# Decode-side attention rescheduled: key preparation moved into the preceding FFN, rope tables and value cache moved to the raw weight buffers, sample scores and values split into smaller jobs, and a separate lag for the value products

A Trainium2 kernel in Tile, reviewed for correctness before it was run.

## The reference

~~~python
import jax, jax.numpy as jnp
from jax import lax
import numpy as np
D_MODEL = 1024
BATCH = 1
SEQ = 512
DEPTH = 2
DEC_BATCH = 8
DEC_SEQ = 1
PAST_LEN = 2048
PAGE_SIZE = 128
N_A_LAYERS = DEPTH // 2
N_B_LAYERS = DEPTH - N_A_LAYERS
POOL_WINDOWS = (2, 4, 8, 16)
N_POOL_GROUPS = len(POOL_WINDOWS)
POOL_GROUP = D_MODEL // N_POOL_GROUPS
POOL_BUF = max(POOL_WINDOWS) - 1
HEAD_DIM = 64
N_HEADS = D_MODEL // HEAD_DIM
N_KV_HEADS = 4
GROUP = N_HEADS // N_KV_HEADS
KV_DIM = N_KV_HEADS * HEAD_DIM
WINDOW = 128
BLOCK = WINDOW
ROT_DIM = HEAD_DIM // 4
ROPE_THETA = 500000.0
D_FF = 2816
EPS = 1e-5
kernel_name = 'yoco_pool_swa_sink_macaron_step'
def _rmsnorm(x, g):
    xf = x.astype(jnp.float32)
    y = xf * lax.rsqrt(jnp.mean(xf * xf, axis=-1, keepdims=True) + EPS)
    return (y * g.astype(jnp.float32)).astype(x.dtype)
def _swiglu(x, wg, wu, wd):
    return (jax.nn.silu(x @ wg) * (x @ wu)) @ wd
def _rope(x, pos):
    half = ROT_DIM // 2
    inv = jnp.power(ROPE_THETA, -jnp.arange(half, dtype=jnp.float32) * (2.0 / ROT_DIM))
    ang = pos.astype(jnp.float32)[:, None] * inv[None, :]
    shp = (1, ang.shape[0]) + (1,) * (x.ndim - 3) + (half,)
    cos = jnp.cos(ang).reshape(shp)
    sin = jnp.sin(ang).reshape(shp)
    xf = x.astype(jnp.float32)
    x1 = xf[..., :half]
    x2 = xf[..., half:ROT_DIM]
    out = jnp.concatenate([x1 * cos - x2 * sin, x2 * cos + x1 * sin, xf[..., ROT_DIM:]], axis=-1)
    return out.astype(x.dtype)
def _pool_mixer(u, buf, pos0, w_pool, scale):
    B, T, D = u.shape
    ext_raw = jnp.concatenate([buf.astype(u.dtype), u], axis=1)
    ext = ext_raw.astype(jnp.float32)
    cs = jnp.concatenate([jnp.zeros((B, 1, D), jnp.float32), jnp.cumsum(ext, axis=1)], axis=1)
    end = cs[:, POOL_BUF + 1:POOL_BUF + 1 + T]
    pos = pos0 + jnp.arange(T)
    means = []
    for gi, w in enumerate(POOL_WINDOWS):
        c0, c1 = gi * POOL_GROUP, (gi + 1) * POOL_GROUP
        start = cs[:, POOL_BUF + 1 - w:POOL_BUF + 1 - w + T, c0:c1]
        cnt = jnp.minimum(w, pos + 1).astype(jnp.float32)[None, :, None]
        means.append((end[..., c0:c1] - start) / cnt)
    pooled = jnp.concatenate(means, axis=-1)
    diff = (pooled - u.astype(jnp.float32)).reshape(B, T, N_POOL_GROUPS, POOL_GROUP)
    mixed = jnp.einsum('btgc,gcd->btgd', diff, w_pool.astype(jnp.float32)).reshape(B, T, D)
    out = (mixed * scale.astype(jnp.float32)).astype(u.dtype)
    return out, ext_raw[:, -POOL_BUF:]
def _sink_attention(q, k, v, mask, sinks):
    s = jnp.einsum('bnqkgd,bnskd->bnkgqs', q.astype(jnp.float32), k.astype(jnp.float32)) * (HEAD_DIM ** -0.5)
    s = jnp.where(mask[None, :, None, None], s, -jnp.inf)
    sink = sinks.astype(jnp.float32).reshape(1, 1, N_KV_HEADS, GROUP, 1, 1)
    m = jnp.maximum(jnp.max(s, axis=-1, keepdims=True), sink)
    p = jnp.exp(s - m)
    denom = jnp.sum(p, axis=-1, keepdims=True) + jnp.exp(sink - m)
    return jnp.einsum('bnkgqs,bnskd->bnqkgd', p / denom, v.astype(jnp.float32))
def _window_attention(q, kk, vv, wb, pos0, sinks):
    B, T = q.shape[0], q.shape[1]
    qpos = pos0 + jnp.arange(T)
    kpos = pos0 - wb + jnp.arange(wb + T)
    if T % BLOCK == 0 and wb == BLOCK:
        nb = T // BLOCK
        qb = q.reshape(B, nb, BLOCK, N_KV_HEADS, GROUP, HEAD_DIM)
        kb = jnp.concatenate([kk[:, :T].reshape(B, nb, BLOCK, N_KV_HEADS, HEAD_DIM),
                              kk[:, wb:].reshape(B, nb, BLOCK, N_KV_HEADS, HEAD_DIM)], axis=2)
        vb = jnp.concatenate([vv[:, :T].reshape(B, nb, BLOCK, N_KV_HEADS, HEAD_DIM),
                              vv[:, wb:].reshape(B, nb, BLOCK, N_KV_HEADS, HEAD_DIM)], axis=2)
        qp = qpos.reshape(nb, BLOCK)
        kp = jnp.concatenate([kpos[:T].reshape(nb, BLOCK), kpos[wb:].reshape(nb, BLOCK)], axis=1)
    else:
        qb, kb, vb = q[:, None], kk[:, None], vv[:, None]
        qp, kp = qpos[None], kpos[None]
    d = qp[:, :, None] - kp[:, None, :]
    mask = (d >= 0) & (d < WINDOW) & (kp[:, None, :] >= 0)
    o = _sink_attention(qb, kb, vb, mask, sinks)
    return o.reshape(B, T, N_HEADS * HEAD_DIM).astype(q.dtype)
def _trunk(x, pos0, pool_bufs, k_buf, v_buf, norm_g, ffn_w_gate, ffn_w_up, ffn_w_down, pool_w,
           pool_scale, kv_norm_g, w_kv, w_q, w_o, attn_sinks, final_norm_g):
    B, T, _ = x.shape
    pos = pos0 + jnp.arange(T)
    wb = k_buf.shape[1]
    new_pool = []
    kk = vv = None
    for l in range(DEPTH):
        if l == N_A_LAYERS:
            kv = _rmsnorm(x, kv_norm_g) @ w_kv
            k_new = _rope(kv[..., :KV_DIM].reshape(B, T, N_KV_HEADS, HEAD_DIM), pos)
            v_new = kv[..., KV_DIM:].reshape(B, T, N_KV_HEADS, HEAD_DIM)
            kk = jnp.concatenate([k_buf.astype(k_new.dtype), k_new], axis=1)
            vv = jnp.concatenate([v_buf.astype(v_new.dtype), v_new], axis=1)
        x = x + 0.5 * _swiglu(_rmsnorm(x, norm_g[l, 0]), ffn_w_gate[l, 0], ffn_w_up[l, 0], ffn_w_down[l, 0])
        h = _rmsnorm(x, norm_g[l, 1])
        if l < N_A_LAYERS:
            out, nbuf = _pool_mixer(h, pool_bufs[l], pos0, pool_w[l], pool_scale[l])
            new_pool.append(nbuf)
        else:
            j = l - N_A_LAYERS
            q = _rope((h @ w_q[j]).reshape(B, T, N_KV_HEADS, GROUP, HEAD_DIM), pos)
            out = _window_attention(q, kk, vv, wb, pos0, attn_sinks[j]) @ w_o[j]
        x = x + out
        x = x + 0.5 * _swiglu(_rmsnorm(x, norm_g[l, 2]), ffn_w_gate[l, 1], ffn_w_up[l, 1], ffn_w_down[l, 1])
    y = _rmsnorm(x, final_norm_g)
    return y, jnp.stack(new_pool, axis=0), kk[:, -wb:], vv[:, -wb:]
def setup_inputs(seed: int = 0) -> dict:
    key = jax.random.key(seed)
    ks = jax.random.split(key, 20)
    f32 = jnp.float32
    wb = min(WINDOW, PAST_LEN)
    nrm = lambda k, s, sc: jax.random.normal(k, s, f32) * sc
    return {
        'x_prompt': nrm(ks[0], (BATCH, SEQ, D_MODEL), 1.0),
        'x_sample': nrm(ks[1], (DEC_BATCH, DEC_SEQ, D_MODEL), 1.0),
        'state_pool': nrm(ks[2], (N_A_LAYERS, DEC_BATCH, POOL_BUF, D_MODEL), 1.0),
        'cache_k_win': nrm(ks[3], (DEC_BATCH, wb, N_KV_HEADS, HEAD_DIM), 1.0),
        'cache_v_win': nrm(ks[4], (DEC_BATCH, wb, N_KV_HEADS, HEAD_DIM), 1.0),
        'norm_g': 1.0 + nrm(ks[5], (DEPTH, 3, D_MODEL), 0.05),
        'ffn_w_gate': nrm(ks[6], (DEPTH, 2, D_MODEL, D_FF), D_MODEL ** -0.5),
        'ffn_w_up': nrm(ks[7], (DEPTH, 2, D_MODEL, D_FF), D_MODEL ** -0.5),
        'ffn_w_down': nrm(ks[8], (DEPTH, 2, D_FF, D_MODEL), D_FF ** -0.5),
        'pool_w': nrm(ks[9], (N_A_LAYERS, N_POOL_GROUPS, POOL_GROUP, POOL_GROUP), POOL_GROUP ** -0.5),
        'pool_scale': 1.0 + nrm(ks[10], (N_A_LAYERS, D_MODEL), 0.1),
        'kv_norm_g': 1.0 + nrm(ks[11], (D_MODEL,), 0.05),
        'w_kv': nrm(ks[12], (D_MODEL, 2 * KV_DIM), D_MODEL ** -0.5),
        'w_q': nrm(ks[13], (N_B_LAYERS, D_MODEL, N_HEADS * HEAD_DIM), D_MODEL ** -0.5),
        'w_o': nrm(ks[14], (N_B_LAYERS, N_HEADS * HEAD_DIM, D_MODEL), (N_HEADS * HEAD_DIM) ** -0.5),
        'attn_sinks': nrm(ks[15], (N_B_LAYERS, N_HEADS), 0.5),
        'final_norm_g': 1.0 + nrm(ks[16], (D_MODEL,), 0.05),
    }
def reference(x_prompt, x_sample, state_pool, cache_k_win, cache_v_win, norm_g, ffn_w_gate, ffn_w_up,
              ffn_w_down, pool_w, pool_scale, kv_norm_g, w_kv, w_q, w_o, attn_sinks, final_norm_g):
    Bp = x_prompt.shape[0]
    pool0 = jnp.zeros((N_A_LAYERS, Bp, POOL_BUF, D_MODEL), x_prompt.dtype)
    kbuf0 = jnp.zeros((Bp, WINDOW, N_KV_HEADS, HEAD_DIM), x_prompt.dtype)
    y_prompt, pool_prompt, k_win_prompt, v_win_prompt = _trunk(
        x_prompt, 0, pool0, kbuf0, kbuf0, norm_g, ffn_w_gate, ffn_w_up, ffn_w_down, pool_w,
        pool_scale, kv_norm_g, w_kv, w_q, w_o, attn_sinks, final_norm_g)
    y_sample, pool_sample, k_win_sample, v_win_sample = _trunk(
        x_sample, PAST_LEN, state_pool, cache_k_win, cache_v_win, norm_g, ffn_w_gate, ffn_w_up,
        ffn_w_down, pool_w, pool_scale, kv_norm_g, w_kv, w_q, w_o, attn_sinks, final_norm_g)
    return (y_prompt, y_sample, pool_prompt, pool_sample, k_win_prompt, v_win_prompt, k_win_sample, v_win_sample)
_drawn_inputs = setup_inputs
def setup_inputs(seed=0):
    import zlib
    import numpy as np
    out = dict(_drawn_inputs(seed))
    spreads = {}
    factors = {'attn_sinks': 8.0}
    for name, (base, spread) in spreads.items():
        noise = np.random.default_rng([zlib.crc32(name.encode()), seed]).standard_normal(out[name].shape)
        drawn = base * np.exp(spread * noise) if base else spread * noise
        out[name] = __import__('jax').numpy.asarray(drawn.astype(out[name].dtype))
    for name, factor in factors.items():
        out[name] = (out[name] * factor).astype(out[name].dtype)
    return out
~~~

## The kernel before

This version passed the check below.

Parts that the change does not touch are left out, as marked.

~~~python
import math
from contextlib import ExitStack
import numpy as np
import concourse.bass as bass
import concourse.tile as tile
from concourse import mybir
from concourse.masks import make_identity
from concourse._compat import with_exitstack
F32 = mybir.dt.float32
F32R = mybir.dt.float32r
I32 = mybir.dt.int32
AF = mybir.ActivationFunctionType
ALU = mybir.AluOpType
AX = mybir.AxisListType
P = 128
D = 1024
KT = 8
FF = 2816
SP = 512
NS = 8
TOK = SP + NS
TW = TOK + NS
H = TOK // 2
PARTS = (8, 8, 6)
LAG = 2
NPL = (3, 2, 2, 2)
HD = 64
NB = SP // P
WINS = (2, 4, 8, 16)
EPS = 1e-5
PAST = 2048
NEG = -1.0e30
C_MASK = 0
C_COS = C_MASK + 512
C_SIN = C_COS + TOK
C_SEL = C_SIN + TOK
C_AB = C_SEL + 32
C_END = C_AB + 2
B_G = 0
B_S = 512
B_T = 520
B_W = 776
def shape_constants():
# ... lines 44 to 48 left out
    c[:, C_MASK + 256 : C_MASK + 512] = np.where(ok, 0.0, NEG)
    pos = np.concatenate([np.arange(SP), np.full(NS, PAST)]).astype(np.float32)
    inv = np.power(500000.0, -np.arange(8) * (2.0 / 16)).astype(np.float32)
    ang = (inv[:, None] * pos[None, :]).astype(np.float32).astype(np.float64)
    cos, sin = np.cos(ang), np.sin(ang)
    c[:, C_COS : C_COS + TOK] = 1.0
    for h in (0, 64):
        c[h : h + 8, C_COS : C_COS + TOK] = cos
        c[h + 8 : h + 16, C_COS : C_COS + TOK] = cos
        c[h : h + 8, C_SIN : C_SIN + TOK] = -sin
        c[h + 8 : h + 16, C_SIN : C_SIN + TOK] = sin
    for gi, w in enumerate(WINS):
        for b in range(NS):
# ... lines 62 to 69 left out
    for gi, w in enumerate(WINS):
# ... lines 71 to 74 left out
        for b in range(NS):
            band[112 + b, gi, B_S + b] = 1.0 / w - 1.0
            band[120 + b, gi, B_S + b] = 1.0 / w
    return c, band
def rows(raw):
    return raw.rearrange("p k c -> p (k c)").rearrange("p (r k c) -> p r k c", r=2, k=KT)
class Weights:
    def __init__(self, nc, rawp, splp, chunks_ahead, ahead):
        self.nc, self.rawp, self.splp = nc, rawp, splp
        self.ca, self.ahead = chunks_ahead, ahead
        self.chunks, self.items = [], []
        self.nl = self.na = self.ns = self.ng = 0
        self.late = None
    def chunk(self, *dmas):
        self.chunks.append([list(dmas), None, None])
        return len(self.chunks) - 1
    def piece(self, ch, view):
        self.items.append([ch, view, None])
    def last(self):
        if self.late is not None:
            self.piece(*self.late)
            self.late = None
    def load(self, i):
        while self.nl <= min(i, len(self.chunks) - 1):
            self.begin(len(self.chunks[self.nl][0]))
            self.nl += 1
    def begin(self, n):
        c = self.chunks[self.nl]
        if c[1] is None:
            c[1] = self.rawp.tile([P, KT, 256], F32, tag="raw", name=f"raw{self.nl}")
# ... lines 105 to 107 left out
    def add_up(self, i):
        while self.na <= min(i, len(self.chunks) - 1):
            c = self.chunks[self.na]
            if c[2]:
                c[2](c[1])
            self.na += 1
    def sums(self, ch, again):
        G, V, tmp = self.nc.gpsimd, self.nc.vector, {}
        def blk(raw, r, c):
            return rows(raw)[:, r - 1, 4 * c - 4 : 4 * c, :]
        def loaded(raw):
            s1 = self.splp.tile([P, 4, P], F32, tag="S", name="S", bufs=4)
# ... lines 120 to 124 left out
        def s2(raw):
            V.tensor_tensor(blk(raw, 1, 1), blk(raw, 1, 1), tmp[1], op=ALU.add)
            return blk(raw, 1, 1)
        def s4(raw):
            V.tensor_tensor(blk(raw, 1, 2), blk(raw, 1, 2), blk(raw, 1, 1), op=ALU.add)
            return blk(raw, 1, 2)
        self.piece(ch, lambda raw: blk(raw, 1, 1))
        self.piece(ch, lambda raw: tmp[1])
# ... lines 133 to 138 left out
    def _split(self, i):
        nc = self.nc
        while self.ns <= min(i, len(self.items) - 1):
# ... lines 142 to 146 left out
            wh = self.splp.tile([P, 4, P], F32R, tag="wh", name="wh")
            wl = self.splp.tile([P, 4, P], F32R, tag="wl", name="wl")
            dh, dl = wh[:, :n, :], wl[:, :n, :]
            if len(src.shape) == 4:
                dh = dh.rearrange("p k (e d) -> p k e d", e=2)
                dl = dl.rearrange("p k (e d) -> p k e d", e=2)
# ... lines 153 to 159 left out
    def get(self):
        self._split(self.ng)
        w = self.items[self.ng][2]
        self.ng += 1
        return w
    def prefetch(self):
        self._split(self.ng - 1 + self.ahead)
@with_exitstack
def yoco_step(ctx, tc, ins, outs):
# ... lines 169 to 172 left out
    V, S, T = nc.vector, nc.scalar, nc.tensor
    cp = ctx.enter_context(tc.tile_pool(name="cp", bufs=1))
    big = ctx.enter_context(tc.tile_pool(name="big", bufs=8))
    rawp = ctx.enter_context(tc.tile_pool(name="rawp", bufs=3))
    splp = ctx.enter_context(tc.tile_pool(name="splp", bufs=6))
    psp = ctx.enter_context(tc.tile_pool(name="psp", bufs=4, space=bass.MemoryType.PSUM))
    cnt = [0]
    def duo():
        cnt[0] += 1
        return psp.tile([P, 2, 512], F32, tag="ps", name=f"ps{cnt[0]}")
    def ps():
        return duo()[:, 0, :]
    def pair(tags, shape, dtype=F32R):
        return tuple(big.tile(shape, dtype, tag=t, name=t) for t in tags)
    XX, TT, HH = ("xh", "xl"), ("th", "tl"), ("hh", "hl")
    def split(dst, src, scale=None):
        hi, lo = dst
        if scale is None:
            S.activation(hi, src, AF.Copy)
            V.tensor_tensor(lo, src, hi.bitcast(F32), op=ALU.subtract)
        else:
            S.activation(hi, src, AF.Copy, scale=scale)
            V.scalar_tensor_tensor(lo, src, scale, hi.bitcast(F32), op0=ALU.mult, op1=ALU.subtract)
    def later(ins):
        return tc.keep_in_program_order(ins)
    W = Weights(nc, rawp, splp, 2, 5)
# ... lines 199 to 275 left out
    ident = cp.tile([P, P], F32, name="ident")
    make_identity(nc, ident)
    ones = cp.tile([P, P], F32, name="ones")
    V.memset(ones, 1.0)
    acc = cp.tile([P, TW], F32, name="acc")
    V.memset(acc[:, TOK:], 0.0)
    x = [cp.tile([P, TOK], F32, name=f"x{k}") for k in range(KT)]
    gT = cp.tile([P, 72], F32, name="gT")
    def gcol(n, k):
        return gT[:, n * 8 + k : n * 8 + k + 1]
    N_KV, N_FIN, N_PS = 6, 7, 8
    r_tok = cp.tile([P, 8], F32, name="r_tok")
    R = cp.tile([P, TOK], F32, name="R")
# ... lines 289 to 292 left out
    def square(k, pool, tag, order=lambda ins: ins):
        sq = pool.tile([P, TOK], F32, tag=tag, name="sq", bufs=1 if tag == "rp0" else 2)
# ... lines 295 to 301 left out
    def rstd_tok():
# ... lines 303 to 307 left out
        v = cp.tile([P, 5], F32, tag="nv", name="nv")
        y = cp.tile([P, 5], F32, tag="ny", name="ny")
        t1 = cp.tile([P, 5], F32, tag="nt", name="nt")
# ... lines 311 to 327 left out
    def terms(w, xx):
        return ((w[0], xx[0]), (w[0], xx[1]), (w[1], xx[0]))
    def mm(w, kk, mov, banks, first, last, halves=(0, 1)):
        for i, (a, b) in enumerate(terms(w, mov)):
            for hf in halves:
# ... lines 333 to 338 left out
                )
    def mm_tile(mov, banks, prefetch=True):
        nk = len(mov)
        n = (nk + 1) // 2
# ... lines 343 to 373 left out
    def plain_tile(tmp, mov, hs, hooks):
# ... lines 375 to 383 left out
        g = tmp.tile([P, TOK], F32, tag="g", name="g")
        t = tmp.tile([P, TOK], F32, tag="t", name="t")
# ... lines 386 to 403 left out
    def strassen_tile(tmp, xx, tt, hs):
        B = lambda src, ks, hf: [tuple(hcols(z, hf) for z in src[k]) for k in ks]
        lo, up = range(4), range(4, 8)
        g = tmp.tile([P, TOK], F32, tag="g", name="g")
        t = tmp.tile([P, TOK], F32, tag="t", name="t")
        sa = tmp.tile([P, TOK], F32, tag="sa", name="sa")
        sb = tmp.tile([P, H], F32, tag="sb", name="sb", bufs=nsb[0])
# ... lines 411 to 431 left out
    def sums(tmp, n, tt):
        for k in range(4):
            xa = tmp.tile([P, TOK], F32, tag="sa", name="xa")
            xb = tmp.tile([P, TOK], F32, tag="sa", name="xb")
            for kk, xn in ((k, xa), (k + 4, xb)):
                S.activation(xn, x[kk], AF.Copy, scale=gcol(n, kk))
            t12 = tmp.tile([P, TOK], F32, tag="sb", name="t12", bufs=nsb[0])
            t34 = tmp.tile([P, TOK], F32, tag="sb", name="t34", bufs=nsb[0])
# ... lines 440 to 451 left out
    def ffn(fi, tmp, mov, hooks, tt, tags, after, before_last=None):
        j = 0
        for pi, n in enumerate(PARTS):
# ... lines 455 to 465 left out
            for m0 in range(0, KT, 2):
# ... lines 467 to 479 left out
                for m in (m0, m0 + 1):
                    if m0:
                        mm_tile(hs, banks[m])
                    u = tmp.tile([P, TOK], F32, tag="sb", name="u", bufs=nsb[0])
# ... lines 484 to 489 left out
    def ff_pool():
        return tc.tile_pool(name="ff", bufs=2)
    def deferred(n, tmp, tag, tags, lst, w=TOK):
        def f(k):
            z = pair(tags, [P, w])
# ... lines 495 to 497 left out
        return f
    def start_hooks(tmp, n, tt, late):
        steps = sums(tmp, n, tt)
        step = lambda: next(steps, None)
# ... lines 502 to 511 left out
    with ff_pool() as tmp:
        grow = tmp.tile([72, P], F32, tag="g", name="grow")
        nc.scalar.dma_start(grow[0:48, :], norm_g.rearrange("l n (k p) -> (l n k) p", p=P))
        xs = [big.tile([NS, 512], F32, tag=t, name="xs") for t in HH]
# ... lines 516 to 520 left out
        sinks = cp.tile([P, 64], F32, name="sinks")
        nsinks = cp.tile([P, 64], F32, name="nsinks")
        sink_s = cp.tile([P, 2], F32, name="sink_s")
        sraw = cp.tile([P, 16], F32, name="sraw")
        xv = x_prompt[0].rearrange("(b p) c -> p b c", p=P)
        xt = {}
        for c in range(4):
            for b2 in range(2):
                xt[c, b2] = big.tile([P, 2, 256], F32, tag=TT[b2], name="xt")
# ... lines 530 to 559 left out
        sel = cp.tile([P, 34], F32, name="sel")
        sts = cp.tile([P, KT, NS], F32, name="sts")
        def pool_prep():
            wp3 = pool_w[0].rearrange("g (k p) c -> p (g k) c", p=P)
            def raw(shape, src):
                r = splp.tile(shape, F32, tag="S", name="pr", bufs=4)
# ... lines 566 to 588 left out
            for i in range(4):
                G = big.tile([P, B_T], F32R, tag="th", name="G")
# ... lines 591 to 594 left out
            for i in range(4):
                S.activation(prep["G", i][:, 512:], raws[8 + i][:, : B_T - 512], AF.Copy)
                bt = big.tile([P, 2, 256], F32R, tag="tl", name="bt")
# ... lines 598 to 602 left out
    with tc.tile_pool(name="pm", bufs=2) as pm:
# ... lines 604 to 606 left out
        r5 = pm.tile([P, 1], F32, name="r5", bufs=1)
# ... lines 608 to 623 left out
        def zt_evac(views):
            zh = pm.tile([P, 5, 256], F32R, tag="zh", name="zh")
            zl = pm.tile([P, 5, 256], F32R, tag="zl", name="zl")
# ... lines 627 to 629 left out
        def band(gi, zz):
            zh, zl = zz
            Gt, (th, tl) = prep["G", gi], (prep["T", gi][:, 0, :], prep["T", gi][:, 1, :])
            G = lambda c: Gt[:, B_G + c : B_G + c + 256]
            for mi in range(2):
# ... lines 635 to 640 left out
                for half, lst in ((0, pl), (1, pr)):
                    for i, (tau, z, b) in enumerate(lst):
# ... lines 643 to 648 left out
                        )
                bs = Gt[:, B_S : B_S + NS]
                T.matmul(pso[:, :NS], zh[:, 4, c], bs, start=True, stop=False)
                T.matmul(pso[:, :NS], zl[:, 4, c], bs, start=False, stop=True)
                V.scalar_tensor_tensor(
                    x[m][:, SP:], pso[:, :NS], gcol(N_PS, m), x[m][:, SP:], op0=ALU.mult, op1=ALU.add
                )
                V.scalar_tensor_tensor(
                    x[m][:, :SP], po, gcol(N_PS, m), x[m][:, :SP], op0=ALU.mult, op1=ALU.add
                )
                z = pair(XX, [P, TOK])
                split(z, x[m], gcol(2, m))
                mov2.append(z)
        mov2 = []
        hx = pm.tile([P, KT, P], F32, name="hx", bufs=1)
        for k in range(KT):
            S.activation(hx[:, k, 0:120], x[k][:, 400:520], AF.Copy, scale=gcol(1, k))
        z0 = zt(0)
# ... lines 667 to 678 left out
        band(3, e3)
        for m in range(KT):
            square(m, pm, "sq", later)
        for a in range(2):
            pt = ps()
            for k in range(4):
                T.transpose(pt[:120, k * P : (k + 1) * P], hx[:, a * 4 + k, 0:120], ident)
            hrow = splp.tile([120, 512], F32, tag="S", name="hrow", bufs=4)
            S.activation(hrow, pt[:120, :], AF.Copy, scale=r_tok[:120, 4:5])
            cols = slice(a * 512, (a + 1) * 512)
            nc.gpsimd.dma_start(pool_prompt[0, 0, :, cols], hrow[97:112, :])
            nc.gpsimd.dma_start(pool_sample[0, :, 14, cols], hrow[112:120, :])
    movk = []
    with ff_pool() as tmp:
        later(nc.sync.dma_start(pool_sample[0, :, 0:14, :], state_pool[0, :, 1:15, :]))
        for dst, src in ((k_win_s, cache_k), (v_win_s, cache_v)):
            later(
                nc.sync.dma_start(
                    dst[:, 0:127].rearrange("b s g d -> b s (g d)"), src[:, 1:128].rearrange("b s g d -> b s (g d)")
                )
            )
        later(nc.sync.dma_start(sraw, attn_sinks.broadcast_to([P, 16])))
        for b in range(NS):
            later(nc.sync.dma_start(sink_s[b * 16 : (b + 1) * 16, 0:1], attn_sinks.rearrange("l h -> h l")))
        tt = {}
        ffn(1, tmp, mov2, start_hooks(tmp, 2, tt, 2), tt, HH, deferred(N_KV, tmp, "g", XX, movk))
    kvs = ExitStack()
    kvp = kvs.enter_context(tc.tile_pool(name="kvp", bufs=1))
    kT = [kvp.tile([P, TOK], F32, tag="kT", name=f"kT{g}", bufs=2) for g in range(2)]
    vtok = kvp.tile([P, NB, 256], F32, name="vtok")
    knew = kvp.tile([NS, 256], F32, name="knew")
    vnew = kvp.tile([NS, 256], F32, name="vnew")
    swap = [i + 8 if i < 8 else i - 8 if i < 16 else i for i in range(32)]
    def rope(out, banks, cosr, sinr, pool, tags):
        n = 1 if tags[0] == "rp0" else 2
        raw = pool.tile([P, TOK], F32, tag=tags[0], name="rp0", bufs=n)
        sw = pool.tile([P, TOK], F32, tag=tags[1], name="rp1", bufs=n)
        S.copy(halves(raw), banks[:, :, :H])
        V.tensor_tensor(out, raw, cosr, op=ALU.mult)
        V.stream_shuffle(sw, raw, swap)
        V.tensor_tensor(sw, sw, sinr, op=ALU.mult)
        V.tensor_tensor(out, out, sw, op=ALU.add)
    mov4 = []
    nsb[0] = 3
    with ff_pool() as tmp:
# ... lines 724 to 730 left out
        cs = rawp.tile([P, 2, TOK], F32, tag="raw", name="cs")
        nc.scalar.dma_start(cs.rearrange("p a t -> p (a t)"), consts[:, C_COS : C_COS + 2 * TOK])
        def kv_pass(after):
            banks = [duo() for _ in range(2)]
            for k0 in (0, 4):
                ws = [W.get(), W.get()]
                W.prefetch()
                for k in range(k0, k0 + 4):
                    for w, bk in zip(ws, banks):
                        mm(w, k - k0, movk[k], bk, k == 0, k == KT - 1)
                    after(k)
            return banks
        def during_k(k):
            if k == 1:
                rstd_tok()
            if k == 3:
                rstd_all()
        mov3, tt = [], {}
        steps = sums(tmp, 3, tt)
        def during_v(k):
            mov3.append(pair(HH, [P, TOK]))
            split(mov3[k], x[k], gcol(3, k))
            if k >= 4:
                next(steps)
# ... lines 755 to 757 left out
        for g in range(2):
            rope(kT[g], kb[g], cs[:, 0, :], cs[:, 1, :], tmp, ("g", "t"))
        vb = kv_pass(during_v)
        vT = [tmp.tile([P, TOK], F32, tag="g", name="vT") for g in range(2)]
        for g in range(2):
            V.tensor_tensor(halves(vT[g]), vb[g][:, :, :H], halves(R), op=ALU.mult)
        def outputs():
            win = tmp.tile([P, 256], F32, tag="t", name="win")
            pk = ps()
            for g in range(2):
                T.transpose(pk[:, g * P : (g + 1) * P], kT[g][:, 384:512], ident)
                T.transpose(pk[:NS, 256 + g * P : 256 + (g + 1) * P], kT[g][:, SP:], ident)
            S.copy(win, pk[:, :256])
            S.copy(knew, pk[:NS, 256:512])
            nc.gpsimd.dma_start(k_win_p[0].rearrange("s g d -> s (g d)"), win)
            nc.gpsimd.dma_start(k_win_s[:, 127].rearrange("b g d -> b (g d)"), knew)
            for b2 in range(2):
                pv = ps()
                for b in (2 * b2, 2 * b2 + 1):
                    for g in range(2):
                        o = (b % 2) * 256 + g * P
                        T.transpose(pv[:, o : o + P], vT[g][:, b * P : (b + 1) * P], ident)
                S.copy(vtok[:, 2 * b2 : 2 * b2 + 2, :], pv.rearrange("p (b c) -> p b c", b=2))
            nc.gpsimd.dma_start(v_win_p[0].rearrange("s g d -> s (g d)"), vtok[:, 3, :])
            pvs = ps()
            for g in range(2):
                T.transpose(pvs[:NS, g * P : (g + 1) * P], vT[g][:, SP:], ident)
            S.copy(vnew, pvs[:NS, :256])
            nc.gpsimd.dma_start(v_win_s[:, 127].rearrange("b g d -> b (g d)"), vnew)
        step = lambda: next(steps, None)
        hooks = [step, outputs] + [step] * 4
        ffn(2, tmp, mov3, hooks, tt, XX, deferred(4, tmp, "g", HH, mov4))
    nsb[0] = 4
    mov5, mov6 = [], []
    with tc.tile_pool(name="at", bufs=2) as at:
        cst = at.tile([P, 512], F32, name="cst", bufs=1)
        nc.scalar.dma_start(cst, consts[:, C_MASK : C_MASK + 512])
        cosq, sinq = pair(XX, [P, TOK], F32)
        nc.scalar.dma_start(cosq, consts[:, C_COS : C_COS + TOK])
        nc.scalar.dma_start(sinq, consts[:, C_SIN : C_SIN + TOK])
        kc = rawp.tile([P, NS, 256], F32, tag="raw", name="kc")
        vc = [splp.tile([P, 2, 256], F32, tag="S", name="vc", bufs=4) for _ in range(4)]
        nc.scalar.dma_start(kc, cache_k.rearrange("b s g d -> s b (g d)"))
        nc.gpsimd.dma_start(kc[0:1], knew)
        for i in range(4):
            nc.scalar.dma_start(vc[i], cache_v[2 * i : 2 * i + 2].rearrange("b s g d -> s b (g d)"))
            nc.gpsimd.dma_start(vc[i][0:1], vnew[2 * i : 2 * i + 2, :])
        qz = at.tile([P, 2, 2, 4, NS], F32, name="qz", bufs=1)
        nc.gpsimd.memset(qz, 0.0)
        oS = at.tile([P, KT, NS], F32, name="oS", bufs=1)
        oT = [big.tile([P, SP], F32, tag="th", name="oT") for t in range(KT)]
        kk, vv = [], []
        for g in range(2):
            kk.append(pair(("tl", "tl"), [P, SP]))
            split(kk[g], kT[g][:, :SP])
        for b2 in range(2):
            vv.append(pair(("tl", "tl"), [P, 2, 256]))
            split(vv[b2], vtok[:, 2 * b2 : 2 * b2 + 2, :])
        def q_half(banks, k0):
            w = W.get()
            W.prefetch()
            for k in range(k0, k0 + 4):
                mm(w, k - k0, mov4[k], banks, k == 0, k == KT - 1)
        def q_evac(t, banks):
            qT = at.tile([P, TOK], F32, tag="qT", name="qT", bufs=1)
            rope(qT, banks, cosq, sinq, at, ("rp0", "rp1"))
            qq = pair(XX, [P, SP])
            split(qq, qT[:, :SP])
            for e in range(2):
                rows = slice(e * 64, e * 64 + 64)
                V.tensor_copy(qz[rows, t // 4, e, t % 4, :], qT[rows, SP:])
            return qq
        class Unit:
            def __init__(self, t, h):
                self.t, self.h = t, h
                self.bs = (2 * h, 2 * h + 1)
            def scores(self):
                qh, ql = qq[self.t]
                kh, kl = kk[self.t // 4]
                pe = duo()
                self.pe = (pe[:, 0, :], pe[:, 1, :])
                for bi, b in enumerate(self.bs):
                    for e in range(2):
                        rows = slice(e * 64, e * 64 + 64)
                        o = self.pe[e][:, bi * 256 : (bi + 1) * 256]
                        qc = slice(b * P, (b + 1) * P)
                        k0 = max(b - 1, 0) * P
                        kc_ = slice(k0, k0 + 256)
                        T.matmul(o, qh[rows, qc], kh[rows, kc_], start=True, stop=False)
                        T.matmul(o, ql[rows, qc], kh[rows, kc_], start=False, stop=False)
                        T.matmul(o, qh[rows, qc], kl[rows, kc_], start=False, stop=True)
            def softmax(self):
                c0 = self.t * 8 + self.h * 4
                mx, nm, es, den = (at.tile([P, 4], F32, tag=n, name=n) for n in ("mx", "nm", "es", "den"))
                self.sms = []
                for bi, b in enumerate(self.bs):
                    if (2 * self.t + self.h) % 3 < 2:
                        sm = at.tile([P, 512], F32, tag="sm", name="sm", bufs=4)
                    else:
                        sm = kvp.tile([P, TOK], F32, tag="kT", name="sm", bufs=2)
                    mk = C_MASK if b == 0 else C_MASK + 256
                    for e in range(2):
                        V.tensor_tensor_reduce(
# ... lines 861 to 863 left out
                            op0=ALU.add,
                            op1=ALU.max,
                            scale=1.0,
                            scalar=NEG,
                            accum_out=mx[:, bi * 2 + e : bi * 2 + e + 1],
                        )
                    self.sms.append(sm)
                V.scalar_tensor_tensor(nm, mx, -1.0, nsinks[:, c0 : c0 + 4], op0=ALU.mult, op1=ALU.min)
                V.tensor_tensor(es, sinks[:, c0 : c0 + 4], nm, op=ALU.add)
                part = lambda i: self.sms[i // 2][:, (i % 2) * 256 : (i % 2) * 256 + 256]
                for i in range(4):
                    S.activation(part(i), part(i), AF.Exp, bias=nm[:, i : i + 1], accum_out=den[:, i : i + 1])
                S.activation(es, es, AF.Exp)
                V.tensor_tensor(den, den, es, op=ALU.add)
                V.reciprocal(den, den)
                for i in range(4):
                    if i % 2:
                        S.activation(part(i), part(i), AF.Copy, scale=den[:, i : i + 1])
                    else:
                        V.tensor_scalar(part(i), part(i), den[:, i : i + 1], None, op0=ALU.mult)
            def turn(self):
                self.pts = []
                both = duo()
                for bi, b in enumerate(self.bs):
                    kts = (0,) if b == 0 else (0, 1)
                    pt = both[:, bi, :]
                    for kt in kts:
                        for e in range(2):
                            T.transpose(
                                pt[:, kt * 256 + e * P : kt * 256 + (e + 1) * P],
                                self.sms[bi][:, e * 256 + kt * P : e * 256 + (kt + 1) * P],
                                ident,
                            )
                    n = len(kts) * 256
                    pp = pair(XX, [P, 512])
                    split(tuple(z[:, :n] for z in pp), pt[:, :n])
                    self.pts.append(pp)
            def values(self):
                gp = self.t // 4
                po = ps()
                for bi, b in enumerate(self.bs):
                    kts = (0,) if b == 0 else (0, 1)
                    pth, ptl = self.pts[bi]
                    n = 0
                    for kt in kts:
                        kb_ = max(b - 1, 0) + kt
                        kc_ = slice(kt * 256, kt * 256 + 256)
                        vs = slice(gp * P, (gp + 1) * P)
                        vh, vl = (z[:, kb_ % 2, vs] for z in vv[kb_ // 2])
                        for a, p_ in ((vh, pth), (vl, pth), (vh, ptl)):
                            T.matmul(
# ... lines 915 to 917 left out
                                start=(n == 0),
                                stop=(n == 3 * len(kts) - 1),
                            )
                            n += 1
                po3 = po.rearrange("p (b e q) -> p b e q", b=2, e=2)
                for e in range(2):
                    rows = slice(e * 64, e * 64 + 64)
                    dst = oT[self.t][rows, self.bs[0] * P : (self.bs[1] + 1) * P].rearrange("p (b q) -> p b q", b=2)
                    S.copy(dst, po3[rows, :, e, :])
        qb, qq = {}, {}
        def q_part(t, h):
            if h == 0:
                qb[t] = duo()
            q_half(qb[t], 4 * h)
        for h in (0, 1):
            q_part(0, h)
        rstd_tok()
        q_part(1, 0)
        rstd_all()
        q_part(1, 1)
        for tab in (cosq, sinq):
            V.scalar_tensor_tensor(tab, tab, 0.125, R, op0=ALU.mult, op1=ALU.mult)
        for h in (0, 1):
            q_part(2, h)
        qq[0] = q_evac(0, qb[0])
        q_parts = {1: [(3, 0), (3, 1)]}
        q_evacs = {0: 1, 1: 2, 2: 3}
        for t in range(4, KT):
            q_parts[2 * t - 6], q_parts[2 * t - 5] = [(t, 0)], [(t, 1)]
            q_evacs[2 * t - 5] = t
        prT = at.tile([P, P], F32, name="prT", bufs=1)
        def turn_keys(b):
            pk = ps()
            for g in range(2):
                T.transpose(pk[:, g * P : (g + 1) * P], kc[:, b, g * P : (g + 1) * P], ident)
            S.copy(kc[:, b, :], pk[:, :256])
        def sample_scores(pd, bs):
            for b in bs:
                for g in range(2):
                    c0 = b * 16 + g * 8
                    T.matmul(
                        pd[:, 0, c0 : c0 + 8],
                        kc[:, b, g * P : (g + 1) * P],
                        qz[:, g, :, :, b],
                        start=True,
                        stop=True,
                    )
        def sample_softmax(pd):
            sT = at.tile([P, P], F32, name="sT", bufs=1)
            V.tensor_copy(sT, pd[:, 0, :P])
            T.transpose(pd[:, 1, :P], sT, ident)
            smx = at.tile([P, 4], F32, name="smx", bufs=1)
            pr = at.tile([P, P], F32, name="pr", bufs=1)
            V.tensor_reduce(smx[:, 0:1], pd[:, 1, :P], axis=AX.X, op=ALU.max)
            V.scalar_tensor_tensor(smx[:, 1:2], smx[:, 0:1], -1.0, sink_s[:, 1:2], op0=ALU.mult, op1=ALU.min)
            S.activation(pr, pd[:, 1, :P], AF.Exp, bias=smx[:, 1:2], accum_out=smx[:, 2:3])
            S.activation(smx[:, 3:4], sink_s[:, 0:1], AF.Exp, bias=smx[:, 1:2])
            V.tensor_tensor(smx[:, 2:3], smx[:, 2:3], smx[:, 3:4], op=ALU.add)
            V.reciprocal(smx[:, 2:3], smx[:, 2:3])
            V.tensor_scalar(pr, pr, smx[:, 2:3], None, op0=ALU.mult)
            return pr
        def sample_values(pd, pr, bs):
            if bs[0] == 0:
                T.transpose(pd[:, 0, :P], pr, ident)
                V.tensor_copy(prT, pd[:, 0, :P])
            pO = pd[:, 1, :P]
            for b in bs:
                for g in range(2):
                    c0 = b * 16 + g * 8
                    T.matmul(
                        pO[:, c0 : c0 + 8],
                        vc[b // 2][:, b % 2, g * P : (g + 1) * P],
                        prT[:, c0 : c0 + 8],
                        start=True,
                        stop=True,
                    )
            if bs[-1] < NS - 1:
                return
            pO5 = pO.rearrange("p (b t e i) -> p e t i b", b=NS, t=2, e=2)
            for e in range(2):
                rows = slice(e * 64, e * 64 + 64)
                for g in range(2):
                    V.tensor_copy(oS[rows, g * 4 : g * 4 + 4, :], pO5[rows, e, g, :, :])
        def o_split():
            t = len(mov5)
            z = pair(HH, [P, TOK])
            split(tuple(a[:, :SP] for a in z), oT[t])
            mov5.append(z)
        def o_samples(t):
            split(tuple(a[:, SP:TOK] for a in mov5[t]), oS[:, t, :])
        parts = {}
        def o_part(m, k0, halves_=(0, 1), after=None):
            if m not in parts:
                parts[m] = duo(), W.get()
                W.prefetch()
            bank, w = parts[m]
            for k in range(k0, k0 + 4):
                mm(w, k - k0, mov5[k], bank, k == k0, k == k0 + 3, halves_)
            if halves_[-1] == 1:
                V.tensor_tensor(halves(x[m]), bank[:, :, :H], halves(x[m]), op=ALU.add)
                del parts[m]
                if after is not None:
                    after(m)
        pd_s, pd_v = [], []
        jobs = {
            10: [lambda: pd_s.append(duo()), lambda: sample_scores(pd_s[0], range(0, 4))],
            11: [lambda: sample_scores(pd_s[0], range(4, 8)), lambda: pd_s.append(sample_softmax(pd_s[0]))],
            12: [lambda: o_part(0, 0, (0,)), lambda: o_part(1, 0, (0,))],
            13: [lambda: pd_v.append(duo()), lambda: sample_values(pd_v[0], pd_s[1], range(8))],
            14: [lambda: o_part(0, 0, (1,)), lambda: o_part(1, 0, (1,))],
            15: [lambda: o_part(2, 0), lambda: o_part(3, 0)],
            16: [lambda: o_part(4, 0), lambda: o_part(5, 0)],
            17: [lambda: o_part(6, 0), lambda: o_part(7, 0)],
        }
        units = [Unit(n // 2, n % 2) for n in range(2 * KT)]
        for n in range(2 * KT + LAG):
            if n < 2 * KT:
                units[n].scores()
            if n >= LAG:
                units[n - LAG].turn()
            for part in q_parts.get(n, ()):
                q_part(*part)
            for job in jobs.get(n, ()):
                job()
            if n < 2 * KT:
                units[n].softmax()
            if n < NS:
                turn_keys(n)
            if n >= LAG:
                units[n - LAG].values()
            if n in q_evacs:
                qq[q_evacs[n]] = q_evac(q_evacs[n], qb[q_evacs[n]])
            if n >= 11:
                while len(mov5) < (n - LAG + 1) // 2:
                    o_split()
                    if n > 13:
                        o_samples(len(mov5) - 1)
            if n == 13:
                for t in range(len(mov5)):
                    o_samples(t)
        after_o = deferred(5, at, "rp0", XX, mov6)
        for m in range(KT):
            o_part(m, 4, after=after_o)
    kvs.close()
    with ff_pool() as tmp:
        tt, yt = {}, {}
        def turn(k, xg):
            pd = duo()
            pa, pb = pd[:, 0, :], pd[:, 1, :]
            for t in range(4):
                T.transpose(pa[:, t * P : (t + 1) * P], xg[:, t * P : (t + 1) * P], ident)
            T.transpose(pb[:120, :P], xg[:, 400:520], ident)
            for t in range(5):
                n = P if t < 4 else 120
                if k % 4 == 0:
                    yt[t, k // 4] = big.tile([P, 512], F32, tag=XX[k // 4], name="yt")
                dst = yt[t, k // 4][:n, (k % 4) * P : (k % 4 + 1) * P]
                src = pa[:, t * P : (t + 1) * P] if t < 4 else pb[:120, :P]
                if t % 2:
                    S.copy(dst, src)
                else:
                    V.tensor_copy(dst, src)
        waiting = []
        def final_after(k):
            square(k, tmp, "g")
            xg = tmp.tile([P, TOK], F32, tag="t", name="xg")
            S.activation(xg, x[k], AF.Copy, scale=gcol(N_FIN, k))
            if waiting:
                turn(*waiting.pop())
            waiting.append((k, xg))
        ffn(3, tmp, mov6, start_hooks(tmp, 5, tt, 1), tt, HH, final_after)
        turn(*waiting.pop())
        rstd_tok()
        for t in range(5):
            n = P if t < 4 else 120
            for a in range(2):
                y = yt[t, a][:n, :]
                if a:
                    S.activation(y, y, AF.Copy, scale=r_tok[:n, t : t + 1])
                else:
                    V.tensor_scalar(y, y, r_tok[:n, t : t + 1], None, op0=ALU.mult)
                cols = slice(a * 512, (a + 1) * 512)
                eng = nc.sync if a else nc.scalar
                if t < 4:
                    eng.dma_start(y_prompt[0, t * P : (t + 1) * P, cols], y)
                else:
                    eng.dma_start(y_sample[:, 0, cols], yt[t, a][112:120, :])
_INS = ['x_prompt', 'x_sample', 'state_pool', 'cache_k_win', 'cache_v_win', 'norm_g', 'ffn_w_gate', 'ffn_w_up',
        'ffn_w_down', 'pool_w', 'pool_scale', 'kv_norm_g', 'w_kv', 'w_q', 'w_o', 'attn_sinks', 'final_norm_g']
_OUTS = [((1, 512, 1024), 'float32'), ((8, 1, 1024), 'float32'), ((1, 1, 15, 1024), 'float32'),
         ((1, 8, 15, 1024), 'float32'), ((1, 128, 4, 64), 'float32'), ((1, 128, 4, 64), 'float32'),
         ((8, 128, 4, 64), 'float32'), ((8, 128, 4, 64), 'float32')]
def kernel(**inputs):
# ... lines 1111 to 1116 left out
    given = {name: np.ascontiguousarray(inputs[name]) for name in _INS}
    given["consts"], given["bands"] = c, band
    for name, a in given.items():
        arrays[f"in_{name}_dram"] = a
        args.append(nc.dram_tensor(f"in_{name}_dram", a.shape, mybir.dt.from_np(a.dtype), kind="ExternalInput").ap())
    outs = []
    for i, (shape, dtype) in enumerate(_OUTS):
        dt = mybir.dt.from_np(np.dtype(dtype))
        outs.append(nc.dram_tensor(f"out_{i}_dram", shape, dt, kind="ExternalOutput").ap())
    with _tile.TileContext(nc, schedule_with_timeline_sim=True) as tc:
        yoco_step(tc, args, outs)
    r = _run(nc, [arrays], core_ids=[0])
    return tuple(r.results[0][f"out_{i}_dram"] for i in range(len(_OUTS)))
~~~

## The change

The change takes work off the start of the attention phase. Loading and turning the cached keys and splitting K and V into high and low parts now run as `attention_prep()` steps inside the previous FFN. The rope tables leave the `XX` buffers for a `raw` slot, and the value cache takes a `raw` slot once the last query has been rotated. Sample scores and values become small single-bank jobs spread over trips 8 to 13, and `VLAG` separates the lag of the value products from that of the transposes.

~~~diff
--- before.py
+++ after.py
@@ -22,8 +22,9 @@
 TW = TOK + NS
 H = TOK // 2
 PARTS = (8, 8, 6)
 LAG = 2
+VLAG = 2
 NPL = (3, 2, 2, 2)
 HD = 64
 NB = SP // P
 WINS = (2, 4, 8, 16)
@@ -783,37 +784,46 @@
             for g in range(2):
                 T.transpose(pvs[:NS, g * P : (g + 1) * P], vT[g][:, SP:], ident)
             S.copy(vnew, pvs[:NS, :256])
             nc.gpsimd.dma_start(v_win_s[:, 127].rearrange("b g d -> b (g d)"), vnew)
+        kc, kk, vv = [], [], []
+        def attention_prep():
+            for i in range(4):
+                kc.append(splp.tile([P, 2, 256], F32, tag="S", name="kc", bufs=4))
+                later(nc.sync.dma_start(kc[i], cache_k[2 * i : 2 * i + 2].rearrange("b s g d -> s b (g d)")))
+                nc.gpsimd.dma_start(kc[i][0:1], knew[2 * i : 2 * i + 2, :])
+            yield
+            for i in range(4):
+                z = pair(("tl", "tl"), [P, SP])
+                if i < 2:
+                    kk.append(z)
+                    split(z, kT[i][:, :SP])
+                else:
+                    vv.append(tuple(a.rearrange("p (b c) -> p b c", b=2) for a in z))
+                    split(vv[-1], vtok[:, 2 * i - 4 : 2 * i - 2, :])
+                if i:
+                    yield
+            for i in range(4):
+                pk = ps()
+                for j in range(4):
+                    T.transpose(pk[:, j * P : (j + 1) * P], kc[i][:, j // 2, (j % 2) * P : (j % 2 + 1) * P], ident)
+                S.copy(kc[i].rearrange("p b c -> p (b c)"), pk)
+                yield
         step = lambda: next(steps, None)
         hooks = [step, outputs] + [step] * 4
-        ffn(2, tmp, mov3, hooks, tt, XX, deferred(4, tmp, "g", HH, mov4))
+        ffn(2, tmp, mov3, hooks, tt, XX, deferred(4, tmp, "g", HH, mov4), attention_prep())
     nsb[0] = 4
     mov5, mov6 = [], []
     with tc.tile_pool(name="at", bufs=2) as at:
         cst = at.tile([P, 512], F32, name="cst", bufs=1)
         nc.scalar.dma_start(cst, consts[:, C_MASK : C_MASK + 512])
-        cosq, sinq = pair(XX, [P, TOK], F32)
-        nc.scalar.dma_start(cosq, consts[:, C_COS : C_COS + TOK])
-        nc.scalar.dma_start(sinq, consts[:, C_SIN : C_SIN + TOK])
-        kc = rawp.tile([P, NS, 256], F32, tag="raw", name="kc")
-        vc = [splp.tile([P, 2, 256], F32, tag="S", name="vc", bufs=4) for _ in range(4)]
-        nc.scalar.dma_start(kc, cache_k.rearrange("b s g d -> s b (g d)"))
-        nc.gpsimd.dma_start(kc[0:1], knew)
-        for i in range(4):
-            nc.scalar.dma_start(vc[i], cache_v[2 * i : 2 * i + 2].rearrange("b s g d -> s b (g d)"))
-            nc.gpsimd.dma_start(vc[i][0:1], vnew[2 * i : 2 * i + 2, :])
+        csq = rawp.tile([P, 2, TOK], F32, tag="raw", name="csq")
+        nc.scalar.dma_start(csq.rearrange("p a t -> p (a t)"), consts[:, C_COS : C_COS + 2 * TOK])
+        cosq, sinq = csq[:, 0, :], csq[:, 1, :]
         qz = at.tile([P, 2, 2, 4, NS], F32, name="qz", bufs=1)
         nc.gpsimd.memset(qz, 0.0)
         oS = at.tile([P, KT, NS], F32, name="oS", bufs=1)
         oT = [big.tile([P, SP], F32, tag="th", name="oT") for t in range(KT)]
-        kk, vv = [], []
-        for g in range(2):
-            kk.append(pair(("tl", "tl"), [P, SP]))
-            split(kk[g], kT[g][:, :SP])
-        for b2 in range(2):
-            vv.append(pair(("tl", "tl"), [P, 2, 256]))
-            split(vv[b2], vtok[:, 2 * b2 : 2 * b2 + 2, :])
         def q_half(banks, k0):
             w = W.get()
             W.prefetch()
             for k in range(k0, k0 + 4):
@@ -939,66 +949,58 @@
             V.scalar_tensor_tensor(tab, tab, 0.125, R, op0=ALU.mult, op1=ALU.mult)
         for h in (0, 1):
             q_part(2, h)
         qq[0] = q_evac(0, qb[0])
-        q_parts = {1: [(3, 0), (3, 1)]}
+        q_parts = {0: [(3, 0)], 1: [(3, 1)]}
         q_evacs = {0: 1, 1: 2, 2: 3}
         for t in range(4, KT):
             q_parts[2 * t - 6], q_parts[2 * t - 5] = [(t, 0)], [(t, 1)]
             q_evacs[2 * t - 5] = t
         prT = at.tile([P, P], F32, name="prT", bufs=1)
-        def turn_keys(b):
+        sT = at.tile([P, P], F32, name="sT", bufs=1)
+        sT4 = sT.rearrange("p (b g i) -> p g b i", b=NS, g=2)
+        def sample_scores(g, b0):
             pk = ps()
-            for g in range(2):
-                T.transpose(pk[:, g * P : (g + 1) * P], kc[:, b, g * P : (g + 1) * P], ident)
-            S.copy(kc[:, b, :], pk[:, :256])
-        def sample_scores(pd, bs):
-            for b in bs:
-                for g in range(2):
-                    c0 = b * 16 + g * 8
-                    T.matmul(
-                        pd[:, 0, c0 : c0 + 8],
-                        kc[:, b, g * P : (g + 1) * P],
-                        qz[:, g, :, :, b],
-                        start=True,
-                        stop=True,
-                    )
-        def sample_softmax(pd):
-            sT = at.tile([P, P], F32, name="sT", bufs=1)
-            V.tensor_copy(sT, pd[:, 0, :P])
-            T.transpose(pd[:, 1, :P], sT, ident)
+            for b in range(b0, b0 + 4):
+                c0 = (b - b0) * 8
+                T.matmul(
+                    pk[:, c0 : c0 + 8], kc[b // 2][:, b % 2, g * P : (g + 1) * P], qz[:, g, :, :, b], start=True, stop=True
+                )
+            V.tensor_copy(sT4[:, g, b0 : b0 + 4, :], pk[:, :32].rearrange("p (b i) -> p b i", b=4))
+        def sample_softmax():
+            pd = ps()
+            T.transpose(pd[:, :P], sT, ident)
             smx = at.tile([P, 4], F32, name="smx", bufs=1)
             pr = at.tile([P, P], F32, name="pr", bufs=1)
-            V.tensor_reduce(smx[:, 0:1], pd[:, 1, :P], axis=AX.X, op=ALU.max)
+            V.tensor_reduce(smx[:, 0:1], pd[:, :P], axis=AX.X, op=ALU.max)
             V.scalar_tensor_tensor(smx[:, 1:2], smx[:, 0:1], -1.0, sink_s[:, 1:2], op0=ALU.mult, op1=ALU.min)
-            S.activation(pr, pd[:, 1, :P], AF.Exp, bias=smx[:, 1:2], accum_out=smx[:, 2:3])
+            S.activation(pr, pd[:, :P], AF.Exp, bias=smx[:, 1:2], accum_out=smx[:, 2:3])
             S.activation(smx[:, 3:4], sink_s[:, 0:1], AF.Exp, bias=smx[:, 1:2])
             V.tensor_tensor(smx[:, 2:3], smx[:, 2:3], smx[:, 3:4], op=ALU.add)
             V.reciprocal(smx[:, 2:3], smx[:, 2:3])
             V.tensor_scalar(pr, pr, smx[:, 2:3], None, op0=ALU.mult)
             return pr
-        def sample_values(pd, pr, bs):
-            if bs[0] == 0:
-                T.transpose(pd[:, 0, :P], pr, ident)
-                V.tensor_copy(prT, pd[:, 0, :P])
-            pO = pd[:, 1, :P]
-            for b in bs:
+        def sample_turn(pr):
+            pk = ps()
+            T.transpose(pk[:, :P], pr, ident)
+            V.tensor_copy(prT, pk[:, :P])
+        def sample_values(b0):
+            pk = ps()
+            for b in range(b0, b0 + 4):
                 for g in range(2):
                     c0 = b * 16 + g * 8
                     T.matmul(
-                        pO[:, c0 : c0 + 8],
-                        vc[b // 2][:, b % 2, g * P : (g + 1) * P],
+                        pk[:, c0 - b0 * 16 : c0 - b0 * 16 + 8],
+                        vc[0][:, b, g * P : (g + 1) * P],
                         prT[:, c0 : c0 + 8],
                         start=True,
                         stop=True,
                     )
-            if bs[-1] < NS - 1:
-                return
-            pO5 = pO.rearrange("p (b t e i) -> p e t i b", b=NS, t=2, e=2)
+            pO5 = pk[:, :64].rearrange("p (b t e i) -> p e t i b", b=4, t=2, e=2)
             for e in range(2):
                 rows = slice(e * 64, e * 64 + 64)
                 for g in range(2):
-                    V.tensor_copy(oS[rows, g * 4 : g * 4 + 4, :], pO5[rows, e, g, :, :])
+                    V.tensor_copy(oS[rows, g * 4 : g * 4 + 4, b0 : b0 + 4], pO5[rows, e, g, :, :])
         def o_split():
             t = len(mov5)
             z = pair(HH, [P, TOK])
             split(tuple(a[:, :SP] for a in z), oT[t])
@@ -1017,39 +1019,46 @@
                 V.tensor_tensor(halves(x[m]), bank[:, :, :H], halves(x[m]), op=ALU.add)
                 del parts[m]
                 if after is not None:
                     after(m)
-        pd_s, pd_v = [], []
+        pr_s, vc = [], []
+        def load_values():
+            vc.append(rawp.tile([P, NS, 256], F32, tag="raw", name="vc"))
+            later(nc.sync.dma_start(vc[0], cache_v.rearrange("b s g d -> s b (g d)")))
+            nc.gpsimd.dma_start(vc[0][0:1], vnew)
         jobs = {
-            10: [lambda: pd_s.append(duo()), lambda: sample_scores(pd_s[0], range(0, 4))],
-            11: [lambda: sample_scores(pd_s[0], range(4, 8)), lambda: pd_s.append(sample_softmax(pd_s[0]))],
-            12: [lambda: o_part(0, 0, (0,)), lambda: o_part(1, 0, (0,))],
-            13: [lambda: pd_v.append(duo()), lambda: sample_values(pd_v[0], pd_s[1], range(8))],
+            8: [lambda: sample_scores(0, 0)],
+            9: [lambda: sample_scores(0, 4)],
+            10: [lambda: sample_scores(1, 0)],
+            11: [lambda: sample_scores(1, 4), lambda: pr_s.append(sample_softmax())],
+            12: [lambda: o_part(0, 0, (0,)), lambda: sample_turn(pr_s[0]), lambda: sample_values(0)],
+            13: [lambda: o_part(1, 0, (0,)), lambda: sample_values(4)],
             14: [lambda: o_part(0, 0, (1,)), lambda: o_part(1, 0, (1,))],
             15: [lambda: o_part(2, 0), lambda: o_part(3, 0)],
             16: [lambda: o_part(4, 0), lambda: o_part(5, 0)],
-            17: [lambda: o_part(6, 0), lambda: o_part(7, 0)],
+            17: [lambda: o_part(6, 0)],
+            18: [lambda: o_part(7, 0)],
         }
         units = [Unit(n // 2, n % 2) for n in range(2 * KT)]
-        for n in range(2 * KT + LAG):
+        for n in range(2 * KT + VLAG):
             if n < 2 * KT:
                 units[n].scores()
-            if n >= LAG:
+            if LAG <= n < 2 * KT + LAG:
                 units[n - LAG].turn()
             for part in q_parts.get(n, ()):
                 q_part(*part)
             for job in jobs.get(n, ()):
                 job()
             if n < 2 * KT:
                 units[n].softmax()
-            if n < NS:
-                turn_keys(n)
-            if n >= LAG:
-                units[n - LAG].values()
+            if n >= VLAG:
+                units[n - VLAG].values()
             if n in q_evacs:
                 qq[q_evacs[n]] = q_evac(q_evacs[n], qb[q_evacs[n]])
+            if n == 9:
+                load_values()
             if n >= 11:
-                while len(mov5) < (n - LAG + 1) // 2:
+                while len(mov5) < (n - VLAG + 1) // 2:
                     o_split()
                     if n > 13:
                         o_samples(len(mov5) - 1)
             if n == 13:
~~~

## The check

The check is the build for the chip, then a run in the instruction-level simulator with its race detector on. The run must end, and the outputs must be finite and agree with the reference within bounds. The ways it can end:

A. it passes
B. a data race: two accesses to the same memory (SBUF, PSUM or DRAM) that nothing orders, a PSUM bank conflict among them
C. a semaphore race: a wait that different increments can meet, or an increment or clear that is not ordered with a wait and can change what the wait sees
D. deadlock or hang: instructions wait on each other for ever, whether the build finds the cycle, the simulator stops, or the run times out
E. NaN or inf turns up in an output or on the way
F. wrong values: finite, but they differ from the reference by more than the check allows
G. a read of memory that was never written or still holds another tile's data, or an access out of bounds
H. the build refuses the kernel: no space, an operand or instruction that the hardware rules do not allow, or a check of the builder such as low-precision accumulation
I. the chip stops the program with an error

## The review, before the run

**Raw slots (highest risk).** `rawp` has `bufs=3`. is unchanged; the tag is now shared by weight chunks, `cs`, `csq` and `vc`, and first writes follow program order.

Number the `w_q` chunks q0–q3 (items 0–15) and the `w_o` chunks o0–o3 (items 16–31), four [P,4,128] items per chunk. `Weights(nc, rawp, splp, 2, 5)` splits five items ahead. The left-out lines of `_split` presumably call `load(ch + ca)` with ca = 2.

- At n=8, getting item 14 splits item 19, so o0 is finished.
- At n=9, `q_part(7, 1)` gets item 15. `prefetch` splits item 20, the first item of o1, and this requests o3.
- Later in the same trip `q_evac(7)` ends `csq`, and only then does `load_values()` write `vc`.

The order is therefore o1, o2, o3, `vc`. o3 takes the slot that `csq` frees, and `vc` must wait for o1. o1 is released when item 23 has been split.

Tags `wh` and `wl` have six slots, so item 23 needs items 16 and 17 released. Their last readers are `o_part(0, 0, (1,))` and `o_part(1, 0, (1,))` at n=14. Those read columns 260–519 of `mov5`, which include the sample columns that `o_samples` fills from `oS`. `oS` comes from `sample_values`, which reads `vc[0]`.

The cycle is: `vc` → o1 release → split of item 23 → `wh` slot → items 16 and 17 consumed → `mov5` samples → `oS` → `vc`. Reordering other ready work cannot break it. The old code had no such cycle, because `vc` sat in tag "S" and only `kc` held a raw slot.

**Job 18.** The loop is `range(2 * KT + VLAG)` = `range(18)`, so n ends at 17. `18: [lambda: o_part(7, 0)]` never runs.
- `W.get()` is positional, so `o_part(0, 4)` would receive the (m=7, first half) weights, and everything through `ffn(3)` would be shifted by one item.
- The first half of the contraction for m=7 is lost as well.
- The shapes still fit, so products would be formed with the wrong weights if the kernel got as far as running.

**PSUM.** Four duos.
- n=0: qb1, qb2, the score duo and qb3 make four; softmax and `q_evac(1)` then free two.
- n=13: parts 0, parts 1, the score duo and the sample `pk` make four, and `pk` is evacuated at once.
- n=14: parts 0, parts 1, the score duo and `both` make four.
- Safe. Each sample matmul is its own start/stop group on its own columns, so a cleared written-bit loses nothing.

**Keys.** `kc` fills the four "S" slots until n=11. The next weight sums that need "S" belong to `ffn(3)`, many chunks later. The sync load and the gpsimd row-0 overwrite hit the same tile and are ordered by dependency tracking. `knew` and `vtok` are written earlier by the `outputs` hook. The eight yields fit eight m steps if the hidden part of `ffn` advances the generator once per m.

**Splits.** Four "tl" pairs fill eight buffers. The `vv` views rearrange 512 into 2×256. Safe.

**Indices.** `sT4[:, g, b0:b0+4, :]` maps to column b·16+g·8+i, as before. `pk[:, c0 - b0*16 ...]` covers 64 columns, and `pO5` with b=4 leaves i=4. `qz` for g=0 is complete by n=2 and for g=1 by n=9, ahead of the jobs at 8 and 10. Safe.

**Others.** `csq` is 1040 floats in a 2048-float slot. `XX` demand falls. With `VLAG == LAG`, the transposed parts are produced and consumed within one trip. No unordered access was found.

**Least trust:** `load_values()` at n==9, behind o3 in the raw tag. The skipped job 18 comes second; it would show only if the hidden load-ahead is shorter than assumed. A slot cycle is reported at build, before any value is compared.

A 3%, B 1%, C 1%, D 57%, E 1%, F 32%, G 2%, H 3%, I 0%.

Forecast: D.

## The result

The version deadlocked.

~~~text
DeadlockException: Deadlock detected!
Tile wh_16455 (needed by I-16457, InstActivation from kernel.py::154) is waiting for a slot of tag 'wh' (without tag= or offset=, a tile's tag is its name) of pool 'splp' (bufs=6); all of that tag's slots are held by wh_15649, wh_15761, wh_15854, wh_15963, wh_16062, wh_16357.
Tile vc_16151 (needed by I-16152, InstDMACopy from kernel.py::1026) is waiting for a slot of tag 'raw' of pool 'rawp' (bufs=3); all of that tag's slots are held by raw109_15247, raw110_15653, raw111_16066.
If the tiles on a line above must be live at the same time, raise bufs= for their tag or give some of them another tag.
  line 1135, in kernel: with _tile.TileContext(nc, schedule_with_timeline_sim=True) as tc:
~~~

## Why

**The fault.** `load_values()` puts `vc` in tag `raw` behind three weight chunks. One of those chunks cannot be released until `vc` has been used. The responsible lines are `vc.append(rawp.tile([P, NS, 256], F32, tag="raw", name="vc"))` and `if n == 9: load_values()`, placed after that trip's `q_part`.

**Naming the tiles.** `q_half` and each new `o_part` take one weight item. The queries use items 0–15 and the first output items are 16, 17 and on. `prefetch` splits five items beyond the one taken. In trip 9, `q_part(7, 1)` takes item 15 and splits item 20. `vc_16151` is written later in that trip, and the last listed `wh` before it is `wh_16062`, so `wh_16062` is item 20. Counting back, `wh_15649` is item 16.

`raw110_15653` comes four numbers after `wh_15649`, and `raw111_16066` four after `wh_16062`. There are four items between them. A chunk therefore holds four items, and splitting a chunk's first item requests the chunk two further on. So `raw109` holds items 20–23, and `raw110` and `raw111` are the next two chunks.

**The order in code.**
- Trip 9: `raw111` is first written, then `vc`. The older holders `raw109` and `raw110` precede both, so `vc` needs `raw109` to finish.
- Trip 12: `o_part(0, 0, (0,))` takes item 16 and splits item 21 (`wh_16357`).
- Trip 13: `o_part(1, 0, (0,))` takes item 17 and splits item 22 (`wh_16455`). Items 16–21 hold all six `wh` slots, so it waits for item 16.
- Trip 14: `o_part(0, 0, (1,))` is the last reader of item 16.
- Trip 15: item 23, the last of `raw109`, would be split.

The trip 14 read covers the second half of the columns. `H` is 260 and the samples sit at 512–519, so it needs `o_samples`, which reads `oS`. `sample_values` fills `oS` in trips 12 and 13 from `vc[0]`.

The cycle is: `vc` waits for `raw109`; `raw109` waits for the split of item 22; that split waits for item 16; item 16 waits for the sample columns; those wait for `vc`. Reordering ready work cannot open it.

The wait of item 22 on a reader in trip 14 is old. The earlier version had it too and passed, because its `vc` was in tag `S`. The new edge is `vc` on `raw`.

**Not part of it.** The holders do not include `csq`. `attention_prep`, `kc` in tag `S`, the regrouped sample scores and `VLAG` add no edge to this cycle.

**Repair (none shown).** The smallest is to call `load_values()` at the end of trip 8, `if n == 8:`, before item 20 is split (not run). `vc` then precedes `raw111`. The slot of items 16–19 can go to `raw110`, and `vc` can take that of `csq`, whose last reader is `q_evac(7)` and which does not depend on `vc`. `raw111` can wait for `raw109` or `vc`. This removes the edge. It also delays a weight load, and its cost was not measured.

**Not settled.** Job `18: [lambda: o_part(7, 0)]` lies beyond `range(2 * KT + VLAG)`, which ends at 17. By the code, the first-half product for m=7 would be dropped, and each later `W.get()` would be one item off. The build stopped before any value existed, so this second fault is not run, and the repair above would leave it in place.

## On a chip

No program reached a chip: the check has no chip run, and the build itself found the cycle. The hang page of the Trainium skill lists an unsatisfiable set of dependencies among the usual causes of kernel hangs, so the same waits, if emitted, would be expected to hang; this was not run.

## The review in hindsight

The review chose the right letter and the right cycle. The deciding step was to place the raw tiles in code order: "The order is therefore o1, o2, o3, `vc`." The tool's list of `raw109`, `raw110` and `raw111` as holders and `vc` as waiter matches it.

It inferred the load-ahead of the left-out lines ("presumably call `load(ch + ca)`"), and the tile numbers bear this out. It also carried the chain through the second-half columns to `oS`, which turns a mere wait into a cycle.

One detail can be added. The review rightly follows item 23, whose split releases o1. The first split to stick is item 22, in trip 13, which already needs item 16.

Its 32% for wrong values came mainly from job 18. That reading of the range is sound, but the build stopped before it could matter.

## What to carry to other kernels

When a tile moves into a tag that a prefetcher also uses, list the tag's tiles in the order in which the code first writes them. For each holder ahead of the new tile, find its last reader. Then ask whether that reader, directly or through slots of any tag, needs something computed from the new tile. A wait on a release coded later can be harmless, as it was for `wh` before this change, and become a deadlock once one more edge closes the loop.
